# A change to a kernel

A Trainium2 kernel in Tile. Each change is traced through the code before it is run; then its result is given, and at the end why.

## The inputs

From the reference program:

~~~python
D_MODEL = 1024
BATCH = 1
SEQ = 512
DEPTH = 1
MEM_LEN = 256
ROPE_THETA = 10000.0
EPS = 1e-6
Q_BLOCK = 128
DSA_HEADS = 8
DSA_HEAD_DIM = 64
IDX_HEADS = 8
IDX_DIM = 64
TOPK_MAX = 256
MLA_HEADS = 8
MLA_NOPE = 64
MLA_ROPE = 32
MLA_QK = MLA_NOPE + MLA_ROPE
MLA_V = 64
MLA_Q_RANK = 256
MLA_KV_RANK = 128
MEM_HEADS = 4
MEM_HEAD_DIM = 64
N_GROUPS = 4
EXPERTS_PER_GROUP = 4
N_EXPERTS = N_GROUPS * EXPERTS_PER_GROUP
TOPK_IN_GROUP = 2
D_EXPERT = 256
DSA_WIDTH = DSA_HEADS * DSA_HEAD_DIM
MLA_WIDTH = MLA_HEADS * MLA_V
IN_SIZES = (DSA_WIDTH, DSA_HEAD_DIM, DSA_HEAD_DIM, IDX_HEADS * IDX_DIM, IDX_DIM, IDX_HEADS,
            MLA_Q_RANK, MLA_KV_RANK, MLA_ROPE, D_MODEL, D_MODEL)
IN_OFFSETS = tuple(int(v) for v in np.cumsum(IN_SIZES)[:-1])
N_IN = int(sum(IN_SIZES))
DEPTH_2 = 2
HEAD_DIM = 64
ROPE_DIM = HEAD_DIM // 4
ROPE_THETA_2 = 500000.0
FOX_HEADS = D_MODEL // (2 * HEAD_DIM)
NSA_HEADS = D_MODEL // (2 * HEAD_DIM)
NSA_KV_GROUPS = 2
CMP_BLOCK = 32
def setup_inputs(seed=0):
    out = dict(first_inputs(seed))
    for name, value in second_inputs(seed + 1).items():
        if name != "x":
            out[name + "_2"] = value
    return out
def setup_inputs(seed=0):
    import zlib
    import numpy as np
    out = dict(_drawn_inputs(seed))
    spreads = {}
    factors = {'dsa_q_norm_g': 8.0,
     'dsa_k_norm_g': 5.503,
     'mla_cq_norm_g': 7.129,
     'mla_ckv_norm_g': 7.236,
     'mla_q_norm_g': 8.0,
     'mla_k_norm_g': 7.876,
     'mem_x_norm_g': 5.473,
     'mem_q_norm_g': 7.843,
     'mem_k_norm_g': 8.0,
     'ev_cmp_pos_k_2': 200.0,
     'ev_cmp_pos_v_2': 78.064,
     'od_lambda_2': 8.0,
     'od_subln_g_2': 200.0,
     'moe_norm_g': 7.529,
     'moe_expert_bias': 8.0,
     'sandwich_g_2': 3.141,
     'mem_norm_g_2': 20.501}
    for name, (base, spread) in spreads.items():
        noise = np.random.default_rng([zlib.crc32(name.encode()), seed]).standard_normal(out[name].shape)
        drawn = base * np.exp(spread * noise) if base else spread * noise
        out[name] = __import__('jax').numpy.asarray(drawn.astype(out[name].dtype))
    for name, factor in factors.items():
        out[name] = (out[name] * factor).astype(out[name].dtype)
    return out
~~~

## The kernel

This version passes the check below. Parts that the changes do not touch are left out, as marked.

~~~python
import math
from contextlib import ExitStack
import numpy as np
import concourse.bass as bass
import concourse.tile as tile
from concourse import mybir
from concourse._compat import with_exitstack
F32 = mybir.dt.float32
F32R = mybir.dt.float32r
I32 = mybir.dt.int32
AF = mybir.ActivationFunctionType
OP = mybir.AluOpType
AX = mybir.AxisListType
PSUM = bass.MemoryType.PSUM
T = 512
D = 1024
EPS = 1e-6
NEG = -1e30
PICKED = -3e38
LAM_INIT = 0.8 - 0.6 * math.exp(-0.3)
FFN_GROUPS = (8, 8, 6)
NEXP = 16
SLOTS = 512
def kt(w):
    return w.reshape(w.shape[0] // 128, 128, w.shape[1]).transpose(1, 0, 2)
def ftile(w, j, n=1):
    p = kt(w)
    return np.concatenate([p[:, :, (j + i) * 128:(j + i + 1) * 128].reshape(128, -1) for i in range(n)], axis=1)
def kcols(w, k, groups):
    r = w[k * 128:(k + 1) * 128]
    return np.concatenate([r[:, a:b] for a, b in groups], axis=1)
IN1 = ((640, 1152), (1152, 1216), (512, 576), (576, 640), (1608, 1640), (1480, 1608), (1216, 1224))
IN2 = ((0, 512), (1224, 1480))
EV1 = ((0, 1024),)
EV2 = ((1024, 1536), (2056, 2312), (1536, 1544), (2824, 2848))
EV3 = ((1544, 2056), (2312, 2824))
def chunk_plan():
    p = []
    def add(key, cols, f):
        if isinstance(key[0], tuple):
            key = key[0] + key[1:]
        p.append((key, cols, f))
    def kouter(key, name, l, groups, ks=8):
        n = sum(b - a for a, b in groups)
        for k in range(ks):
            add((key, k), n, lambda a, k=k: kcols(a[name][l], k, groups))
    def tiles(key, name, l, j0, j1, per=1, off=0, k=8):
        for j in range(j0, j1, per):
            add((key, j), per * k * 128, lambda a, j=j: ftile(a[name][l][:, off:], j, per))
    def rows(key, names, l, n, per, cols):
        for c in range(n):
            def f(a, c=c):
                ws = [a[x][l] for x in names]
                w = np.concatenate(ws, axis=1)
                return kt(w)[:, c * per:(c + 1) * per].reshape(128, -1)
            add((key, c), per * cols, f)
    kouter('in1', 'w_in', 0, IN1)
    kouter('in2', 'w_in', 0, IN2)
    tiles('gd', 'w_in', 0, 0, 8, off=1640)
    tiles('gm', 'w_in', 0, 0, 8, off=2664)
    for k in range(2):
        add(('uq', k), 768, lambda a, k=k: kcols(a['mla_w_uq'][0], k, ((0, 768),)))
    def ukv(a):
        w = a['mla_w_ukv'][0].reshape(128, 8, 2, 64)
        return w.transpose(0, 2, 1, 3).reshape(128, 1024)
    add(('ukv', 0), 1024, ukv)
    def brd(a, j):
        w = a['w_branch_dsa'][0].reshape(2, 4, 64, D).transpose(1, 0, 2, 3).reshape(512, D)
        return ftile(w, j, 2)
    for j in range(0, 8, 2):
        add(('brd', j), 1024, lambda a, j=j: brd(a, j))
    rows('mkv', ('mem_w_kv',), 0, 4, 2, 512)
    tiles('brm', 'w_branch_mla', 0, 0, 8, per=2, k=4)
    tiles('wout', 'w_out', 0, 0, 8)
    rows('mq', ('mem_w_q',), 0, 2, 4, 256)
    tiles('mo', 'mem_w_o', 0, 0, 8, per=4, k=2)
    for e in range(NEXP + 1):
        if e < NEXP:
            for c in range(4):
                def gu(a, e=e, c=c):
                    w = np.concatenate([a['moe_w_gate'][0][e], a['moe_w_up'][0][e]], axis=1)
                    return kt(w)[:, 2 * c:2 * c + 2].reshape(128, 1024)
                add(('eg', e, c), 1024, gu)
        if e > 0:
            for c in range(2):
                add(('ed', e - 1, c), 1024, lambda a, e=e - 1, c=c: a['moe_w_down'][0][e][c * 128:(c + 1) * 128])
    kouter('ev1', 'ev_w_in_2', 0, EV1)
    kouter('ev2', 'ev_w_in_2', 0, EV2)
    kouter('ev3', 'ev_w_in_2', 0, EV3)
    for kvi, n in enumerate(('ev_cmp_w1_k_2', 'ev_cmp_w1_v_2')):
        for c in range(2):
            add(('cw1', kvi, c), 1024, lambda a, n=n, c=c: kt(a[n][0])[:, 8 * c:8 * c + 8].reshape(128, 1024))
    for l in range(2):
        if l == 0:
            tiles('evo', 'ev_w_out_2', 0, 0, 8)
        else:
            for r in range(3):
                kouter('od%d' % (r + 1), 'od_w_in_2', 0, ((1024 * r, 1024 * r + 1024),))
            tiles('odo', 'od_w_out_2', 0, 0, 8)
        rows(('kv2', l), ('ca_wk_2', 'ca_wv_2'), l, 4, 2, 512)
        rows(('cq2', l), ('ca_wq_2',), l, 2, 4, 256)
        tiles(('co2', l), 'ca_wo_2', l, 0, 8, per=4, k=2)
        f0 = 0
        for gi, nf in enumerate(FFN_GROUPS):
            for f in range(f0, f0 + nf):
                add(('fg', l, f), 1024, lambda a, l=l, f=f: ftile(a['ffn_wg_2'][l], f))
                add(('fu', l, f), 1024, lambda a, l=l, f=f: ftile(a['ffn_wu_2'][l], f))
            for j in range(8):
                add(('fd', l, gi, j), nf * 128,
                    lambda a, l=l, j=j, f0=f0, nf=nf: ftile(a['ffn_wd_2'][l][f0 * 128:(f0 + nf) * 128], j))
            f0 += nf
    return p
WHOLE = ('cw1',)
PCOL = {}
CMOE = {}
EVC = {}
BROW = {}
CST = {}
def layout_sizes():
    o = 0
    for n, w in (('g_attn', 8), ('g_memx', 8), ('g_mem', 8), ('g_moe', 8), ('g_cq', 2), ('g_ckv', 1),
                 ('sand', 96), ('g_mem2', 16), ('subln', 1)):
        PCOL[n] = (o, w)
        o += w
    PCOL['_'] = o
    o = 0
    for n, w in (('dsa_q', 64), ('dsa_k', 64), ('mla_q', 96), ('mla_k', 96), ('mem_q', 64), ('mem_k', 64)):
        BROW[n] = (o, w)
        o += w
    BROW['_'] = o
    o = 0
    for n, w in (('ident', 128), ('mask', 512), ('freq', 40)):
        CST[n] = (o, w)
        o += w
    CST['_'] = o
    o = 0
    for n, w in (('before', 128), ('ones', 128), ('iota', 16), ('base', 16), ('bias', 16), ('tok', 4)):
        CMOE[n] = (o, w)
        o += w
    CMOE['_'] = o
    o = 0
    for n, w in (('upto', 128), ('cmask', 128), ('pos', 32), ('w2k', 128), ('w2v', 64), ('fb', 8)):
        EVC[n] = (o, w)
        o += w
    EVC['_'] = o
layout_sizes()
def pack(a):
    a = {k: np.asarray(v) for k, v in a.items()}
    out = {}
    plan = chunk_plan()
    out['wall'] = np.concatenate([np.ascontiguousarray(f(a), dtype=np.float32).reshape(-1) for _, _, f in plan])
    x = a['x'][0]
    out['xT'] = np.ascontiguousarray(kt(x.T))
    out['xtok'] = np.ascontiguousarray(kt(x))
    for n, m in (('mem', a['mem'][0]), ('mem2', a['mem_2'][0])):
        out[n + 'T'] = np.ascontiguousarray(kt(m.T))
        out[n + 'tok'] = np.ascontiguousarray(kt(m))
    out['pos'] = np.ascontiguousarray(np.concatenate(
        [a['positions'][0].reshape(4, 128).T, a['positions_2'][0].reshape(4, 128).T], axis=1))
    def col(v):
        return v.reshape(-1, 128).T
    pc = [col(a['attn_norm_g'][0]), col(a['mem_x_norm_g'][0]), col(a['mem_norm_g'][0]), col(a['moe_norm_g'][0]),
          col(a['mla_cq_norm_g'][0]), col(a['mla_ckv_norm_g'][0]),
          col(a['sandwich_g_2'].reshape(-1)), col(a['mem_norm_g_2'].reshape(-1)), col(a['od_subln_g_2'][0])]
    out['pcol'] = np.ascontiguousarray(np.concatenate(pc, axis=1))
    out['brow'] = np.concatenate([a[n][0].reshape(-1) for n in (
        'dsa_q_norm_g', 'dsa_k_norm_g', 'mla_q_norm_g', 'mla_k_norm_g', 'mem_q_norm_g', 'mem_k_norm_g')])
    f1 = np.power(np.float64(10000.0), -(np.arange(32, dtype=np.float32) / np.float32(32)).astype(np.float64))
    f2 = np.power(np.float64(500000.0), -(np.arange(0, 16, 2, dtype=np.float32) / np.float32(16)).astype(np.float64))
    freq = np.concatenate([f1, f2]).astype(np.float32)
    i = np.arange(128)
    tri = np.where(i[None, :] <= i[:, None], 0.0, NEG).astype(np.float32)
    cst = [np.eye(128, dtype=np.float32), np.zeros((128, 384), np.float32), tri,
           np.broadcast_to(freq[None], (128, 40))]
    def row(v):
        return np.broadcast_to(np.asarray(v, np.float32)[None], (128, len(v)))
    out['cmoe'] = np.ascontiguousarray(np.concatenate([
        (i[:, None] < i[None, :]).astype(np.float32), np.ones((128, 128), np.float32), row(np.arange(16) - 64),
        row(np.arange(16) * SLOTS), row(a['moe_expert_bias'][0]), (i[:, None] + 128 * np.arange(4)).astype(np.float32)],
        axis=1))
    out['gmoe'] = np.ascontiguousarray(a['moe_norm_g'][0])
    out['wr'] = np.ascontiguousarray(kt(np.concatenate([a['moe_w_group'][0], a['moe_w_expert'][0]], axis=1)))
    q = i[:, None, None] + 128 * np.arange(4)[None, :, None]
    c = np.arange(32)[None, None, :]
    cmask = np.where((c < 31) & (16 * c + 31 <= q), 0.0, NEG).astype(np.float32).reshape(128, 128)
    w2k = a['ev_cmp_w2_k_2'][0]
    out['evc'] = np.ascontiguousarray(np.concatenate([
        (i[:, None] <= i[None, :]).astype(np.float32), cmask,
        a['ev_cmp_pos_k_2'][0].reshape(16, 128).T, a['ev_cmp_pos_v_2'][0].reshape(16, 128).T,
        w2k, w2k, a['ev_cmp_w2_v_2'][0], row(a['ev_fox_fbias_2'][0])], axis=1))
    out['lam'] = np.ascontiguousarray(a['od_lambda_2'][0].reshape(-1))
    tab = np.zeros((NEXP * SLOTS, 4), np.int32)
    tab[:, 1] = T + np.arange(NEXP * SLOTS) % 128
    out['table'] = tab.view(np.float32)
    out['cst'] = np.ascontiguousarray(np.concatenate(cst, axis=1).astype(np.float32))
    return out
@with_exitstack
def body(ctx: ExitStack, tc: tile.TileContext, io, dbg=None):
    nc = tc.nc
    V, A, G, PE, SP = nc.vector, nc.scalar, nc.gpsimd, nc.tensor, nc.sync
    big = ctx.enter_context(tc.tile_pool(name="big", bufs=16))
    pt = ctx.enter_context(tc.tile_pool(name="pt", bufs=21))
    wpool = ctx.enter_context(tc.tile_pool(name="wp", bufs=4))
    small = ctx.enter_context(tc.tile_pool(name="small", bufs=1))
    const = ctx.enter_context(tc.tile_pool(name="const", bufs=1))
    dram = ctx.enter_context(tc.tile_pool(name="dram", bufs=1, space=bass.MemoryType.DRAM))
    psum = ctx.enter_context(tc.tile_pool(name="ps", bufs=8, space=PSUM))
    ctx.enter_context(tc.manual_schedule())
    def q4(name, shape=(128, 2048), dt=F32):
        return big.tile(list(shape), dt, name=name, tag="q4")
    def tl(name, shape=(128, 512), dt=F32):
        return pt.tile(list(shape), dt, name=name, tag="t")
    def sm(name, n, dt=F32):
        assert n <= 64
        return small.tile([128, n], dt, name=name, tag="s" if n <= 8 else "m", bufs=32 if n <= 8 else 7)
    def bank(shape=(128, 512), dt=F32):
        return psum.tile(list(shape), dt, name="bank", tag="b")
    def f32(ap):
        return ap.bitcast(F32)
    def drain(gen):
        for _ in gen or ():
            pass
    def dbg_stop(name):
        if dbg is None or dbg.get('stop') != name:
            return False
        for j in range(8):
            SP.dma_start(io['out_0'][:, j], X(j))
        return True
    cst = const.tile([128, CST['_']], F32, name="cst")
    pcol = const.tile([128, PCOL['_']], F32, name="pcol")
    brow = const.tile([128, BROW['_']], F32, name="brow")
    posi = const.tile([128, 8], I32, name="posi")
    ones = const.tile([128, 1], F32, name="ones")
    def cs(n):
        o, w = CST[n]
        return cst[:, o:o + w]
    def pc(n, i=0):
        o, _ = PCOL[n]
        return pcol[:, o + i:o + i + 1]
    def br(n):
        o, w = BROW[n]
        return brow[:, o:o + w]
    ident = cs('ident')
    identr = const.tile([128, 128], F32R, name="identr")
    def mask(qt):
        m = cs('mask')
        return m[:, 384 - 128 * qt:512]
    plan = chunk_plan()
    offs = np.cumsum([0] + [128 * c for _, c, _ in plan])
    AHEAD, SPLIT = 2, 1
    ws = {'dma': 0, 'split': 0, 'pos': 0}
    raws, his, los = {}, {}, {}
    def w_dma(i):
        key, c, _ = plan[i]
        raws[i] = wpool.tile([128, c], F32, name="wraw", tag="raw", bufs=3)
        src = bass.AP(tensor=io['wall'].tensor, offset=io['wall'].offset + int(offs[i]), ap=[[c, 128], [1, c]])
        SP.dma_start(raws[i], src)
    def w_split(i):
        c = plan[i][1]
        his[i] = wpool.tile([128, c], F32R, name="whi", tag="hi", bufs=2)
        A.activation(his[i], raws[i], AF.Copy)
        los[i] = wpool.tile([128, c], F32R, name="wlo", tag="lo", bufs=2)
        V.tensor_sub(los[i], raws.pop(i), f32(his[i]))
    def prefetch(upto):
        while ws['dma'] < min(upto, len(plan)):
            w_dma(ws['dma'])
            ws['dma'] += 1
    def weight(*key):
        i = ws['pos']
        assert plan[i][0] == key, (plan[i][0], key)
        ws['pos'] += 1
        prefetch(i + AHEAD + 1)
        while ws['split'] < min(i + SPLIT + 1, len(plan)):
            if plan[ws['split']][0][0] not in WHOLE:
                w_split(ws['split'])
            ws['split'] += 1
        return his.pop(i), los.pop(i)
    def weight_raw(*key):
        i = ws['pos']
        assert plan[i][0] == key and key[0] in WHOLE, (plan[i][0], key)
        ws['pos'] += 1
        prefetch(i + AHEAD + 1)
        ws['split'] = max(ws['split'], i + 1)
        return raws.pop(i)
    state = {'act': None}
    def lnexp():
        if state['act'] != 'lnexp':
            A.preload_act_table_set('natural_log_exp_and_others')
            state['act'] = 'lnexp'
    def tables(name):
        state['act'] = name
    def rstd(ss, n, dim, eps=EPS):
        lnexp()
        v = sm("rv", n)
        V.tensor_scalar(v, ss, 1.0 / dim, eps, op0=OP.mult, op1=OP.add)
        y = sm("ry", n)
        A.activation(y, v, AF.Ln)
        A.activation(y, y, AF.Exp, scale=-0.5)
        u = sm("ru", n)
        V.tensor_mul(u, y, y)
        V.scalar_tensor_tensor(u, u, -0.5, v, op0=OP.mult, op1=OP.mult)
        r = sm("rr", n)
        V.scalar_tensor_tensor(r, u, 1.5, y, op0=OP.add, op1=OP.mult)
        return r
    def bcast_rows(r, n=4):
        b = bank()
        for i in range(n):
            PE.transpose(b[:, i * 128:(i + 1) * 128], r[:, i:i + 1].to_broadcast([128, 128]), ident)
        R = tl("R")
        A.activation(R[:, :n * 128], b[:, :n * 128], AF.Copy)
        return R
    def mm3(out, sh, sl, mh, ml, start, stop):
        PE.matmul(out, sh, mh, start=start, stop=False)
        PE.matmul(out, sh, ml, start=False, stop=False)
        PE.matmul(out, sl, mh, start=False, stop=stop)
    def split_to(hi, lo, src, scale=None):
        if scale is None:
            A.activation(hi, src, AF.Copy)
            V.tensor_sub(lo, src, f32(hi))
        else:
            A.activation(hi, src, AF.Copy, scale=scale)
            V.scalar_tensor_tensor(lo, src, scale, f32(hi), op0=OP.mult, op1=OP.subtract)
    def proj_tok(keys, groups, HH, HL, evac, ntt=4, nk=8, per=1, ncols=None, hook=None):
        banks = {(tt, g): bank() for tt in range(ntt) for g in range(len(groups))}
        for k in range(nk):
            if k % per == 0:
                wh, wl = weight(*keys[k // per])
            o = (k % per) * (ncols or 0)
            for tt in range(ntt):
                sh, sl = HH(k)[:, tt * 128:(tt + 1) * 128], HL(k)[:, tt * 128:(tt + 1) * 128]
                for g, (c, n) in enumerate(groups):
                    PE.matmul(banks[tt, g][:, :n], sh, wh[:, o + c:o + c + n], start=(k == 0), stop=False)
                    PE.matmul(banks[tt, g][:, :n], sh, wl[:, o + c:o + c + n], start=False, stop=False)
                for g, (c, n) in enumerate(groups):
                    PE.matmul(banks[tt, g][:, :n], sl, wh[:, o + c:o + c + n], start=False, stop=(k == nk - 1))
                if k == nk - 1:
                    if tt == 0:
                        drain(hook)
                    evac(tt, [banks[tt, g][:, :n] for g, (c, n) in enumerate(groups)])
            if hook is not None:
                next(hook, None)
    def proj_feat(out, wh, wl, HH, HL, nk=8, cols=slice(None), w0=0, start=True, stop=True):
        for k in range(nk):
            o = w0 + k * 128
            mm3(out, wh[:, o:o + 128], wl[:, o:o + 128], HH(k)[:, cols], HL(k)[:, cols],
                start and k == 0, stop and k == nk - 1)
    def attention(units, la=3):
        n = len(units)
        for s in range(n + la + 4):
            u = s - la - 3
            if 0 <= u < n:
                for f in units[u].get('after', ()):
                    f()
            u = s - la - 1
            if 0 <= u < n:
                U = units[u]
                w = U['w']
                V.tensor_sub(U['ptl'], U['tb'][:, :w].rearrange("p (a b) -> p a b", b=128), f32(U['pth']))
                U['tb'] = None
            u = s - la
            if 0 <= u < n:
                U = units[u]
                w = U['w']
                tb = bank()
                for j in range(w // 128):
                    PE.transpose(tb[:, j * 128:(j + 1) * 128], U['p'][:, j * 128:(j + 1) * 128], ident)
                U['pth'], U['ptl'] = U['dest']()
                A.activation(U['pth'], tb[:, :w].rearrange("p (a b) -> p a b", b=128), AF.Copy)
                U['tb'] = tb
                U['p'] = None
            u = s - 1
            if 0 <= u < n:
                U = units[u]
                U['norm'](U)
            for i in (range(3) if s == 0 else (s + 2,)):
                if i < n:
                    for f in units[i].get('pre', ()):
                        f()
            if s < n:
                U = units[s]
                w = U['w']
                U['st'] = sm("st", 8)
                for m, key in enumerate(('s', 's2')):
                    if key not in U:
                        continue
                    b = bank()
                    ops = U[key]()
                    for i, (l, r) in enumerate(ops):
                        PE.matmul(b[:, :w], l, r, start=(i == 0), stop=(i == len(ops) - 1))
                    p = U['p2' if m else 'p'] = tl("p")
                    mx, l = U['st'][:, 2 * m:2 * m + 1], U['st'][:, 2 * m + 1:2 * m + 2]
                    V.tensor_tensor_reduce(p[:, :w], b[:, :w], U['mask'](), -U['scale'], 3e38, OP.add, OP.min, mx)
                    A.activation(p[:, :w], p[:, :w], AF.Exp, bias=mx, scale=-1.0, accum_out=l)
            yield
    def pt_tiles(H, shape):
        if 'pt' not in H:
            H['pt'] = [q4("pt", shape, F32R) for _ in range(2)]
        return H['pt']
    def softmax_norm(U):
        st, w = U['st'], U['w']
        V.reciprocal(st[:, 4:5], st[:, 1:2])
        G.tensor_scalar(U['p'][:, :w], U['p'][:, :w], st[:, 4:5], 0.0, op0=OP.mult, op1=OP.add)
    def causal_dest(PTh, PTl, qt):
        a = 128 * qt
        e = a + 384 * qt + 128
        def v(t):
            if qt == 0:
                return t[:, None, a:a + 128]
            return bass.AP(tensor=t.tensor, offset=t.offset + a, ap=[list(t.ap[0]), [384, qt + 1], [1, 128]])
        return v(PTh), v(PTl)
    def pv_causal(b, Vh, Vl, PTh, PTl, first, last):
        for kb in range(4):
            n = 512 - 128 * kb
            mh, ml = PTh[:, 512 * kb:512 * kb + n], PTl[:, 512 * kb:512 * kb + n]
            mm3(b[:, 128 * kb:], Vh(kb), Vl(kb), mh, ml, first and kb == 0, last and kb == 3)
    SP.dma_start(pcol, io['pcol'])
    x0 = [q4("x0", (128, 4, 512)) for _ in range(2)]
    for k in range(8):
        SP.dma_start(x0[k // 4][:, k % 4], io['xT'][:, k])
        if k < 3:
            prefetch(k + 1)
    SP.dma_start(cst, io['cst'])
    A.activation(identr, ident, AF.Copy)
    SP.dma_start(posi, io['pos'])
    xt = [q4("xt", (128, 2, 1024)) for _ in range(2)]
    for i in range(2):
        SP.dma_start(xt[i], io['xtok'][:, 2 * i:2 * i + 2])
    b0 = io['brow']
    SP.dma_start(brow, bass.AP(tensor=b0.tensor, offset=b0.offset, ap=[[0, 128], [1, BROW['_']]]))
    lnexp()
    V.memset(ones, 1.0)
    def new_h():
        HH = [q4("hh", (128, 4, 512), F32R) for _ in range(2)]
        HL = [q4("hl", (128, 4, 512), F32R) for _ in range(2)]
        return (lambda k: HH[k // 4][:, k % 4]), (lambda k: HL[k // 4][:, k % 4])
    HH, HL = new_h()
    w_split(0)
    ws['split'] = 1
    for k in range(8):
        split_to(HH(k), HL(k), x0[k // 4][:, k % 4], pc('g_attn', k))
    def tok_rstd(xt, n, name):
        ssx = sm("ssx", n)
        scr = q4("scr", (128, 1024))
        for tt in range(n):
            A.activation(scr, xt(tt), AF.Square, accum_out=ssx[:, tt:tt + 1])
        return rstd(ssx, n, D)
    def sincos(ang, nfree, phase, out):
        kk = tl("kk", (128, 256))
        w = kk[:, :nfree]
        V.tensor_scalar(w, ang, 1.0 / (2 * math.pi), phase / (2 * math.pi), op0=OP.mult, op1=OP.add)
        V.tensor_scalar(w, w, 12582912.0, None, op0=OP.add)
        V.tensor_scalar(w, w, -12582912.0, None, op0=OP.add)
        c1 = 6.28125
        c2 = float(np.float32(np.floor((2 * math.pi - c1) * 2 ** 22) / 2 ** 22))
        c3 = 2 * math.pi - c1 - c2
        V.scalar_tensor_tensor(out, w, -c1, ang, op0=OP.mult, op1=OP.add)
        V.scalar_tensor_tensor(out, w, -c2, out, op0=OP.mult, op1=OP.add)
        V.scalar_tensor_tensor(out, w, -c3, out, op0=OP.mult, op1=OP.add)
        lim = 3.1415925
        if phase:
            V.tensor_scalar(out, out, phase, lim, op0=OP.add, op1=OP.min)
        else:
# ... lines 463 to 465 left out
    def swap_halves(dst, src, S, half, nh):
        V.tensor_mul(dst[..., :half], src[..., half:2 * half], S[..., :half])
        V.tensor_mul(dst[..., half:2 * half], src[..., :half], S[..., half:])
    cos2 = const.tile([128, 4, 16], F32, name="cos2")
    sin2 = const.tile([128, 4, 16], F32, name="sin2")
    tabs = {}
    r1 = {}
    def prelude():
# ... lines 474 to 500 left out
        for n in ('dsa_q', 'dsa_k'):
            g = br(n)
            CS = tl("CS" + n, (128, 4, 128))
            C, S = CS[:, :, :64], CS[:, :, 64:]
# ... lines 505 to 508 left out
        for n in ('mla_q', 'mla_k'):
            g = br(n)
            CS = tl("CS" + n, (128, 4, 128))
            C, S = CS[:, :, :96], CS[:, :, 96:]
# ... lines 513 to 524 left out
    IK, DK, DV, KPE, CKV, IW = (slice(a, b) for a, b in
                                ((0, 64), (64, 128), (128, 192), (192, 224), (224, 352), (352, 360)))
    def ev1(tt, bs):
        r = r1['r'][:, tt:tt + 1]
        A.activation(qi[:, tt], bs[0], AF.Copy, scale=r)
        V.tensor_scalar(g2[:, tt], bs[1], r, None, op0=OP.mult)
# ... lines 531 to 538 left out
    def rope64(t, tt, C, S, nh, bc):
        a = tl("ra", (128, nh, 64))
        Cb = C[:, tt, None, :].to_broadcast([128, nh, 64]) if bc else C
        Sb = S[:, tt, None, :].to_broadcast([128, nh, 64]) if bc else S
        G.tensor_mul(a, t, Cb)
        b = tl("rb", (128, nh, 64))
        swap_halves(b, t, Sb, 32, nh)
        V.tensor_add(t, a, b)
    def ev2(tt, bs):
        A.activation(qa[:, tt], bs[0], AF.Copy, scale=r1[:, tt:tt + 1])
        V.tensor_scalar(cq[tt], bs[1], r1[:, tt:tt + 1], None, op0=OP.mult)
    def key_stack(src, K, nt=4):
        kd = tl("kd", (128, nt, 128))
        G.tensor_scalar(kd[:, :, :64], src, 1.0, 0.0, op0=OP.mult, op1=OP.add)
        G.tensor_scalar(kd[:, :, 64:], src, 1.0, 0.0, op0=OP.mult, op1=OP.add)
        b = bank()
        for tt in range(nt):
            PE.transpose(b[:, tt * 128:(tt + 1) * 128], kd[:, tt], ident)
        split_to(K[0], K[1], b[:, :nt * 128])
    def query_stack(Q, src, n):
        qs = tl("qs", (128, n, 128), F32R)
        A.activation(qs[:, :, :64], src, AF.Copy)
        V.tensor_sub(qs[:, :, 64:], src, f32(qs[:, :, :64]))
        b = bank()
        for i in range(n):
            PE.transpose(b.bitcast(F32R)[:, i * 128:(i + 1) * 128], qs[:, i], identr)
        A.activation(Q, b[:, :n * 128], AF.Copy)
    KI = [tl("ki1", dt=F32R), tl("ki2", dt=F32R)]
    KA = [tl("ka1", dt=F32R), tl("ka2", dt=F32R)]
# ... lines 568 to 599 left out
    VA = [va[:, 0], va[:, 1]]
# ... lines 601 to 620 left out
    def latents():
        CQ = q4("cqT", (128, 4, 512), F32R)
        CK = [tl("ckT", dt=F32R) for _ in range(2)]
# ... lines 624 to 633 left out
    def index_scores():
        groups = [(t, hg) for t in (1, 2, 3) for hg in range(2)]
        Qs = {}
        def prep(i):
            t, hg = groups[i]
            Qs[i] = tl("qit", (128, 4, 128), F32R)
            query_stack(Qs[i].rearrange("p a b -> p (a b)"),
                        qi[:, t, hg * 256:(hg + 1) * 256].rearrange("p (h d) -> p h d", d=64), 4)
        prep(0)
        for i, (t, hg) in enumerate(groups):
# ... lines 644 to 648 left out
            Q = Qs.pop(i)
# ... lines 650 to 663 left out
    def topk_rounds(qt):
        w = 128 * (qt + 1)
        s_ = sc[qt]
        for i in range(16):
            m8 = sm("m8", 8)
            V.max(m8, s_[:, :w])
            V.match_replace(s_[:, :w], m8, s_[:, :w], PICKED)
            if i == 15:
                V.tensor_scalar(s_[:, :w], s_[:, :w], -2e38, NEG, op0=OP.is_gt, op1=OP.mult)
            yield
# ... lines 674 to 692 left out
    OA = [q4("oa", (128, 4, 512), F32R) for _ in range(2)]
    def dsa_units():
        us = []
        for qt in range(4):
            ob = {}
            for hg in range(2):
                Q = {}
                def prep(qt=qt, hg=hg, Q=Q):
                    Q['t'] = tl("qt", (128, 4, 128), F32R)
                    query_stack(Q['t'].rearrange("p a b -> p (a b)"),
                                qa[:, qt, hg * 256:(hg + 1) * 256].rearrange("p (h d) -> p h d", d=64), 4)
                def pv(qt=qt, hg=hg, Q=Q, ob=ob):
                    if hg == 0:
                        ob['b'] = bank()
                    b = ob['b']
                    sl = slice(0, 128) if hg == 0 else slice(64, 192)
                    for kb in range(qt + 1):
                        mm3(b, VA[0][:, kb, sl], VA[1][:, kb, sl], Q['pt'][0][:, kb], Q['pt'][1][:, kb],
                            hg == 0 and kb == 0, hg == 1 and kb == qt)
                    if hg == 1:
                        bv = b.rearrange("p (h q) -> p h q", q=128)
                        o = [OA[i][:, :, qt * 128:(qt + 1) * 128] for i in range(2)]
                        split_to(o[0], o[1], bv)
# ... lines 716 to 727 left out
    def chain(*gens):
        for g in gens:
            yield from g
# ... lines 731 to 746 left out
    CQ, CK = latents()
    mq = [q4("mq", (128, 4, 4, 96)) for _ in range(2)]
    mk = [q4("mk", (128, 4, 4, 96)) for _ in range(2)]
    VM = [q4("vm", (128, 4, 512), F32R) for _ in range(2)]
    def evk(tt, bs):
        for a in range(2):
            A.activation(mk[a][:, tt, :, :64], bs[0][:, a * 256:(a + 1) * 256].rearrange("p (h d) -> p h d", d=64),
                         AF.Copy)
            G.tensor_copy(mk[a][:, tt, :, 64:], kpe[:, tt, None, :].to_broadcast([128, 4, 32]))
        split_to(VM[0][:, tt], VM[1][:, tt], bs[1])
    def evq(tt, bs):
        A.activation(mq[0][:, tt].rearrange("p h d -> p (h d)"), bs[0], AF.Copy)
        V.tensor_copy(mq[1][:, tt].rearrange("p h d -> p (h d)"), bs[1])
# ... lines 760 to 762 left out
    def mla_norm(a):
# ... lines 764 to 774 left out
        for tt in range(4):
            for i, (t, n) in enumerate(((mq[a], 'mla_q'), (mk[a], 'mla_k'))):
                C, S = tabs[n]
# ... lines 778 to 784 left out
    def branch_dsa():
        for j in range(8):
            if j % 2 == 0:
                wh, wl = weight('brd', j)
            b = bank()
            proj_feat(b, wh, wl, lambda k: OA[0][:, k], lambda k: OA[1][:, k], nk=4, w0=(j % 2) * 512)
            g = gates['gd', j]
            V.scalar_tensor_tensor(g, g, 1.0, b, op0=OP.add, op1=OP.mult)
            yield
# ... lines 794 to 798 left out
    OB = [q4("ob", (128, 4, 512), F32R) for _ in range(2)]
    def head_units(nh, prep, s_ops, pv, scale, norm=softmax_norm):
        us = []
        for h in range(nh):
            H = {}
            def pre(h=h, H=H):
                prep(h, H)
# ... lines 806 to 816 left out
    def mla_prep(h, H):
        for n, src in (('q', mq), ('k', mk)):
            b = bank()
            for tt in range(4):
                PE.transpose(b[:96, tt * 128:(tt + 1) * 128], src[h // 4][:, tt, h % 4], ident)
            H[n] = [tl("m" + n, dt=F32R) for _ in range(2)]
            split_to(H[n][0][:96], H[n][1][:96], b[:96])
    def mla_s(h, H, qt, w):
        q = [t[:96, qt * 128:(qt + 1) * 128] for t in H['q']]
        k = [t[:96, :w] for t in H['k']]
        return [(q[0], k[0]), (q[0], k[1]), (q[1], k[0])]
    def mla_pv(h, H):
        b = bank()
        c = (h // 2) * 128
        pv_causal(b, lambda kb: VM[0][:, kb, c:c + 128], lambda kb: VM[1][:, kb, c:c + 128],
                  H['pt'][0], H['pt'][1], True, True)
        p = slice((h % 2) * 64, (h % 2) * 64 + 64)
        split_to(OB[0][p, h // 2], OB[1][p, h // 2], b[p])
# ... lines 835 to 858 left out
        def ev(tt, bs):
            A.activation(kk[:, tt], bs[0][:, :256], AF.Copy, scale=r[:, tt:tt + 1])
            v = bs[0][:, 256:].rearrange("p (a b d) -> p a b d", a=2, b=2)
            d = [vp[:, i, tt].rearrange("p a (c d) -> p a c d", d=64)[:, :, 0:3:2] for i in range(2)]
            for a in range(2):
                split_to(d[0][:, a], d[1][:, a], v[:, a], r[:, tt:tt + 1])
# ... lines 865 to 874 left out
    def head_norm(t, n, g):
        ss = sm("hn", 4 * n)
        for tt in range(n):
            s_ = tl("sqh", (128, 4, 64))
            A.activation(s_, t[:, tt].rearrange("p (h d) -> p h d", d=64), AF.Square)
            V.tensor_reduce(ss[:, 4 * tt:4 * tt + 4], s_, axis=AX.X, op=OP.add)
        r = rstd(ss, 4 * n, 64)
        for tt in range(n):
            x = t[:, tt].rearrange("p (h d) -> p h d", d=64)
            V.tensor_mul(x, x, r[:, 4 * tt:4 * tt + 4, None].to_broadcast([128, 4, 64]))
            G.tensor_mul(x, x, br(g)[:, None, :].to_broadcast([128, 4, 64]))
    mkv = mem_kv('mem', [('mkv', c) for c in range(4)], lambda k: pc('g_mem', k), 'mem_k')
    drain(mkv)
    MH, ML = new_h()
# ... lines 889 to 901 left out
    def X(j):
        return xs[j // 4][:, j % 4]
    class Stat:
        def __init__(self):
            self.acc = None
        def add(self, src):
            if self.acc is None:
                self.acc = tl("acc")
                A.activation(self.acc, src, AF.Square)
            else:
                s_ = tl("sqs")
                A.activation(s_, src, AF.Square)
                G.tensor_add(self.acc, self.acc, s_)
        def rstd(self):
            b = bank()
            for tt in range(4):
                PE.matmul(b[:, tt:tt + 1], self.acc[:, tt * 128:(tt + 1) * 128], ones, start=True, stop=True)
            s_ = sm("ssb", 4)
            V.tensor_copy(s_, b[:, :4])
            return rstd(s_, 4, D)
# ... lines 922 to 937 left out
    H = new_h()
# ... lines 939 to 941 left out
    def cross_attention(name, qkeys, okey, H, st, qnorm, gain, Hn, each=None, finish=None):
        qc = q4("qc", (128, 4, 256))
        rr = {}
        def ev(tt, bs):
            if tt == 0:
                rr['r'] = st.rstd()
            A.activation(qc[:, tt], bs[0], AF.Copy, scale=rr['r'][:, tt:tt + 1])
# ... lines 949 to 952 left out
        OC = q4("oc", (128, 2, 2, 512), F32R)
        us = []
        ob = {}
        for h in range(4):
            S = {}
            def pre(h=h, S=S):
                S['q'] = tl("qt", (128, 4, 128), F32R)
                query_stack(S['q'].rearrange("p a b -> p (a b)"), qc[:, :, h * 64:(h + 1) * 64], 4)
            def pv(h=h, S=S):
                i, odd = h // 2, h % 2
                if not odd:
                    ob['b'] = bank()
                b = ob['b']
                sl = slice(64, 192) if odd else slice(0, 128)
                for kb in range(2):
                    mm3(b, vp[:, 0, kb, i, sl], vp[:, 1, kb, i, sl], S['pt'][0][:, kb], S['pt'][1][:, kb],
                        odd == 0 and kb == 0, odd == 1 and kb == 1)
                if odd:
                    split_to(OC[:, 0, i], OC[:, 1, i], b)
# ... lines 972 to 982 left out
        OH, OL = (lambda k: OC[:, 0, k]), (lambda k: OC[:, 1, k])
# ... lines 984 to 990 left out
    def mc(n):
        o, w = CMOE[n]
        return cm[:, o:o + w]
# ... lines 994 to 996 left out
    hx = dram.tile([T, D], F32, name="hx")
    yx = dram.tile([T + 128, D], F32, name="yx")
    table = dram.tile([NEXP * SLOTS, 4], F32, name="table")
# ... lines 1000 to 1024 left out
    L = tl("L", (128, 4, 20))
# ... lines 1026 to 1028 left out
    def b3(ap, n):
        return ap[:, :, None].to_broadcast([128, ap.shape[1], n])
    def rowc(n, k=4):
        return mc(n)[:, None, :].to_broadcast([128, k, mc(n).shape[1]])
    def red(out, src, op):
        V.tensor_reduce(out, src, axis=AX.X, op=op)
    def first_of(eq, out, low, width):
        t = tl("fo", (128, 4, width))
        V.tensor_mul(t, eq, mc('iota')[:, None, :width].to_broadcast([128, 4, width]))
        red(low, t, OP.min)
        V.tensor_tensor(out, mc('iota')[:, None, :width].to_broadcast([128, 4, width]), b3(low, width),
                        op=OP.is_equal)
    def tile3(name, w):
        return tl(name, (128, 4, w))
# ... lines 1043 to 1069 left out
    for c in range(2):
        red(mx, s16, OP.max)
        o1 = tile3("o1", 16)
        V.tensor_tensor(o1, s16, b3(mx, 16), op=OP.is_equal)
        lo = sm("lo", 4)
        first_of(o1, o1, lo, 16)
        if c == 0:
            V.scalar_tensor_tensor(s16, o1, NEG, s16, op0=OP.mult, op1=OP.add)
# ... lines 1078 to 1083 left out
    M = tl("M", (128, 4, 16), F32R)
# ... lines 1085 to 1088 left out
    before, allones = tri[:, 0], tri[:, 1]
# ... lines 1090 to 1101 left out
    slot = sm("slot", 8)
# ... lines 1103 to 1130 left out
    def load_slots(j):
        s_ = tl("slots", (128, NEXP, 4))
        SP.dma_start(s_, table.rearrange("(e j p) w -> j p e w", j=SLOTS // 128, p=128)[j])
        return s_
    def expert_parts(sl, wfun):
        S = {}
        def gather(e):
            S[e] = {}
            g = S[e]['g'] = q4("gath", (128, D))
            G.indirect_dma_start(out=g, out_offset=None, in_=hx,
                                 in_offset=bass.IndirectOffsetOnAxis(ap=sl[:, e, 0:1].bitcast(I32), axis=0))
        def turn(e):
            h = S[e]['h'] = q4("ht", (128, 2, 8, 128), F32R)
            g = S[e].pop('g')
            for i in range(2):
                b = bank()
                for k in range(4):
                    PE.transpose(b[:, k * 128:(k + 1) * 128], g[:, (4 * i + k) * 128:(4 * i + k + 1) * 128], ident)
                split_to(h[:, 0, 4 * i:4 * i + 4], h[:, 1, 4 * i:4 * i + 4], b.rearrange("p (k t) -> p k t", t=128))
# ... lines 1150 to 1199 left out
    def weight_again(*key):
        i = where[key]
        c = plan[i][1]
        raw = q4("wraw", (128, c))
        SP.dma_start(raw, bass.AP(tensor=io['wall'].tensor, offset=io['wall'].offset + int(offs[i]),
                                  ap=[[c, 128], [1, c]]))
        hi, lo = q4("whi", (128, c), F32R), q4("wlo", (128, c), F32R)
        split_to(hi, lo, raw)
        return hi, lo
    n_most = nc.values_load(mosti[0:1, 0:1], min_val=0, max_val=2 * T)
    with tc.If(n_most > 128):
# ... lines 1211 to 1216 left out
    H = new_h()
# ... lines 1218 to 1227 left out
    def sand(l, i, j):
        return pc('sand', (6 * l + i) * 8 + j)
    def rope16(x, tt, nh):
        v = x[:, :, :16]
        C = cos2[:, tt, None, :].to_broadcast([128, nh, 16])
        S = sin2[:, tt, None, :].to_broadcast([128, nh, 16])
        b = tl("rb2", (128, nh, 16))
        swap_halves(b, v, S, 8, nh)
        G.tensor_mul(v, v, C)
        V.tensor_add(v, v, b)
    def heads(t):
        return t.rearrange("p (h d) -> p h d", d=64)
    def guarded_norm(U):
        st, w = U['st'], U['w']
        G.tensor_scalar(st[:, 1:2], st[:, 1:2], 1e-30, 0.0, op0=OP.max, op1=OP.add)
        V.reciprocal(st[:, 4:5], st[:, 1:2])
        G.tensor_scalar(U['p'][:, :w], U['p'][:, :w], st[:, 4:5], U.get('gate', 0.0), op0=OP.mult,
                        op1=OP.mult if 'gate' in U else OP.add)
    def out_to_y(key, OH, OL, nk, per):
        y = [q4("y", (128, 4, 512)) for _ in range(2)]
        st = Stat()
        for j in range(8):
            if j % per == 0:
                wh, wl = weight(*key, j)
            b = bank()
            proj_feat(b, wh, wl, OH, OL, nk=nk, w0=(j % per) * nk * 128)
            A.activation(y[j // 4][:, j % 4], b, AF.Copy)
            st.add(b)
        return y, st
    def sandwich(y, st, l, i, nxt):
        R = bcast_rows(st.rstd())
        st2 = Stat()
        H = new_h() if nxt is not None else None
# ... lines 1261 to 1270 left out
    xspill = dram.tile([128, 8, 512], F32, name="xspill")
    def spill():
        for i in range(2):
            SP.dma_start(xspill[:, 4 * i:4 * i + 4], xs[i])
    def unspill():
        for i in range(2):
            xs[i] = q4("x", (128, 4, 512))
            SP.dma_start(xs[i], xspill[:, 4 * i:4 * i + 4])
    def even_attention(H, st):
        rr = {}
        def rcol(tt):
            return rr['r'][:, tt:tt + 1]
        fq = q4("fq", (128, 4, 512))
        fk = q4("fk", (128, 4, 512))
        def e1(tt, bs):
            if tt == 0:
                A.activation(fq[:, tt], bs[0], AF.Copy)
                V.tensor_copy(fk[:, tt], bs[1])
                rr['r'] = st.rstd()
                G.tensor_scalar(fq[:, tt], fq[:, tt], rcol(tt), 0.0, op0=OP.mult, op1=OP.add)
                V.tensor_scalar(fk[:, tt], fk[:, tt], rcol(tt), None, op0=OP.mult)
                return
            A.activation(fq[:, tt], bs[0], AF.Copy, scale=rcol(tt))
            V.tensor_scalar(fk[:, tt], bs[1], rcol(tt), None, op0=OP.mult)
# ... lines 1295 to 1297 left out
        def ec(n):
            o, w = EVC[n]
            return c2[:, o:o + w]
        cmpx = [tl("cmpx", (128, 4, 128)) for _ in range(2)]
        fg = tl("fg", (128, 4, 32))
        FV = [q4("fv", (128, 4, 512), F32R) for _ in range(2)]
        def e2(tt, bs):
            split_to(FV[0][:, tt], FV[1][:, tt], bs[0], rcol(tt))
            for a in range(2):
                V.tensor_scalar(cmpx[a][:, tt], bs[1][:, a * 128:(a + 1) * 128], rcol(tt), None, op0=OP.mult)
            V.tensor_scalar(fg[:, tt], bs[1][:, 256:], rcol(tt), None, op0=OP.mult)
        proj_tok([('ev2', k) for k in range(8)], ((0, 512), (512, 288)), H[0], H[1], e2)
        dqk = q4("dqk", (128, 2, 2, 512), F32R)
        DQ, DK = dqk[:, 0], dqk[:, 1]
# ... lines 1312 to 1350 left out
        def e3(tt, bs):
            A.activation(nq[:, tt], bs[0], AF.Copy, scale=rcol(tt))
            V.tensor_scalar(kvt[:, tt].rearrange("p a c -> p (a c)"), bs[1], rcol(tt), None, op0=OP.mult)
        gates = tl("gates", (128, 4, 24))
        def between():
            for tt in range(4):
                rope16(heads(cmpx[0][:, tt]), tt, 2)
            A.activation(gates, fg[:, :, 8:], AF.Exp, scale=-1.0)
            V.tensor_scalar(gates, gates, 1.0, None, op0=OP.add)
            V.reciprocal(gates, gates)
            yield
        proj_tok([('ev3', k) for k in range(8)], ((0, 512), (512, 512)), H[0], H[1], e3, hook=between())
        drain(decay())
        OF = [q4("of", (128, 4, 512), F32R) for _ in range(2)]
        ON = {}
        def fox_prep(h, S):
            S['q'] = tl("qt", (128, 4, 128), F32R)
            query_stack(S['q'].rearrange("p a b -> p (a b)"), fq[:, :, h * 64:(h + 1) * 64], 4)
            S['k'] = [tl("k1", dt=F32R), tl("k2", dt=F32R)]
            key_stack(fk[:, :, h * 64:(h + 1) * 64], S['k'])
        def fox_s(h, S, qt, w):
            p = slice(32 * (h % 4), 32 * (h % 4) + 4)
            return [(S['q'][:, qt], S['k'][0][:, :w]), (S['q'][:, qt], S['k'][1][:, :w]),
                    (DQ[p, h // 4, qt * 128:(qt + 1) * 128], DK[p, h // 4, :w])]
        ob = {}
        def fox_pv(h, S):
            b = bank()
            c = (h // 2) * 128
            pv_causal(b, lambda kb: FV[0][:, kb, c:c + 128], lambda kb: FV[1][:, kb, c:c + 128],
                      S['pt'][0], S['pt'][1], True, True)
            p = slice((h % 2) * 64, (h % 2) * 64 + 64)
            split_to(OF[0][p, h // 2], OF[1][p, h // 2], b[p])
        KS, NV = {}, {}
        def nsa_keys():
            for tt in range(4):
                rope16(heads(nq[:, tt]), tt, 8)
                yield
                for a in (0, 2):
                    rope16(heads(kvt[:, tt, a]), tt, 2)
                yield
            for n, a in (('s', 0), ('w', 2)):
                KS[n] = q4("ks" + n, (128, 2, 2, 512), F32R)
                for g in range(2):
                    key_stack(kvt[:, :, a, g * 64:(g + 1) * 64], (KS[n][:, g, 0], KS[n][:, g, 1]))
                    yield
        def nsa_values():
            for n, a in (('s', 1), ('w', 3)):
                nv = q4("nv", (128, 2, 4, 2, 2, 64), F32R)
                NV[n] = [nv[:, i].rearrange("p k g c d -> p k g (c d)") for i in range(2)]
                s = kvt[:, :, a].rearrange("p t (g d) -> p t g d", d=64)
                for c in range(2):
                    A.activation(nv[:, 0, :, :, c], s, AF.Copy)
                    V.tensor_sub(nv[:, 1, :, :, c], s, f32(nv[:, 0, :, :, c]))
                    yield
        CM = {}
# ... lines 1406 to 1455 left out
        def nsa_units():
            us = []
            for h in range(8):
                g = h // 4
                S = {}
                def pre(h=h, g=g, S=S):
                    S['q'] = tl("qt", (128, 4, 128), F32R)
                    query_stack(S['q'].rearrange("p a b -> p (a b)"), nq[:, :, h * 64:(h + 1) * 64], 4)
# ... lines 1464 to 1477 left out
                def cmp_norm(h=h, S=S):
                    z, m = S['z'], S['m']
                    V.tensor_reduce(m[:, 4:8], z, axis=AX.X, op=OP.add)
                    V.tensor_scalar(m[:, 4:8], m[:, 4:8], 1e-30, None, op0=OP.max)
                    V.reciprocal(m[:, 4:8], m[:, 4:8])
                    V.tensor_mul(m[:, 4:8], m[:, 4:8], gates[:, :, 3 * h])
                    G.tensor_mul(z, z, b3(m[:, 4:8], 32))
                def cmp_turn(S=S):
                    b = bank()
                    for qt in range(4):
                        PE.transpose(b[:32, qt * 128:(qt + 1) * 128], S['z'][:, qt], ident)
                    S['c'] = [tl("pc", dt=F32R) for _ in range(2)]
                    split_to(S['c'][0][:32], S['c'][1][:32], b[:32])
                def pv(n, h=h, g=g, S=S):
                    if n == 's':
                        S['b'] = bank()
                    b = S['b']
                    pt_ = S[n]['pt']
                    pv_causal(b, lambda kb: NV[n][0][:, kb, g], lambda kb: NV[n][1][:, kb, g], pt_[0], pt_[1],
                              n == 's', False)
                    if n == 'w':
                        c = S['c']
                        mm3(b, CM['v'][0][:32, g], CM['v'][1][:32, g], c[0][:32], c[1][:32], False, True)
                        p = slice((h % 2) * 64, (h % 2) * 64 + 64)
                        split_to(ON['h'][p, h // 2], ON['l'][p, h // 2], b[p])
# ... lines 1503 to 1534 left out
    def odd_attention(H, st):
        rr = {}
        def rcol(tt):
            return rr['r'][:, tt:tt + 1]
        QD = [q4("qd", (128, 4, 512)) for _ in range(2)]
# ... lines 1540 to 1553 left out
        KD = [q4("kd", (128, 4, 512)) for _ in range(2)]
        def ropes(ts):
            for tt in range(4):
                for t in ts:
                    rope16(heads(t[:, tt]), tt, 8)
                yield
        def o2(tt, bs):
            for a in range(2):
                if a:
                    V.tensor_scalar(KD[a][:, tt], bs[a], rcol(tt), None, op0=OP.mult)
                else:
                    A.activation(KD[a][:, tt], bs[a], AF.Copy, scale=rcol(tt))
        proj_tok([('od2', k) for k in range(8)], ((0, 512), (512, 512)), H[0], H[1], o2, hook=ropes(QD))
        VD = [[q4("vd", (128, 4, 512), F32R) for _ in range(2)] for _ in range(2)]
        def o3(tt, bs):
            for a in range(2):
                split_to(VD[0][a][:, tt], VD[1][a][:, tt], bs[a], rcol(tt))
        lam = sm("lam", 4)
        def lambdas():
            lp = tl("lp", (128, 4, 64))
            a = io['lam']
            SP.dma_start(lp, bass.AP(tensor=a.tensor, offset=a.offset, ap=[[0, 128], [64, 4], [1, 64]]))
            t = tl("lpm", (128, 2, 64))
            V.tensor_mul(t, lp[:, 0:4:2], lp[:, 1:4:2])
            V.tensor_reduce(lam[:, :2], t, axis=AX.X, op=OP.add)
            lnexp()
            A.activation(lam[:, :2], lam[:, :2], AF.Exp)
            V.tensor_sub(lam[:, 2:3], lam[:, 1:2], lam[:, 0:1])
            V.tensor_scalar(lam[:, 3:4], lam[:, 2:3], -LAM_INIT, None, op0=OP.add)
            yield
        proj_tok([('od3', k) for k in range(8)], ((0, 512), (512, 512)), H[0], H[1], o3,
                 hook=chain(ropes(KD), lambdas()))
        OD = {}
        fin = {}
        def finish_half(a):
            ss, O = fin.pop(a)
            s_ = sm("sd", 16)
            V.tensor_copy(s_, ss[:, :16])
            r = rstd(s_, 16, 128)
            OD[a] = [q4("od", (128, 4, 512), F32R) for _ in range(2)]
            gcol = sm("gcol", 1)
            V.tensor_scalar(gcol, pc('subln'), 1.0 - LAM_INIT, None, op0=OP.mult)
            for h in range(4):
                R = bcast_rows(r[:, 4 * h:4 * h + 4])
                V.tensor_mul(O[:, h], O[:, h], R)
                split_to(OD[a][0][:, h], OD[a][1][:, h], O[:, h], gcol)
        def diff_norm(U):
            st, w = U['st'], U['w']
            G.tensor_scalar(st[:, 1:4:2], st[:, 1:4:2], 1e-30, 0.0, op0=OP.max, op1=OP.add)
            V.reciprocal(st[:, 4:6], st[:, 1:4:2])
            V.tensor_mul(st[:, 5:6], st[:, 5:6], lam[:, 3:4])
            G.tensor_scalar(U['p'][:, :w], U['p'][:, :w], st[:, 4:5], 0.0, op0=OP.mult, op1=OP.add)
            V.scalar_tensor_tensor(U['p'][:, :w], U['p2'][:, :w], st[:, 5:6], U['p'][:, :w], op0=OP.mult, op1=OP.add)
            U['p2'] = None
        def d_prep(h, S):
            a, c = h // 4, (h % 4) * 128
            S['q'], S['k'] = [], []
            for m in range(2):
                s = slice(c + 64 * m, c + 64 * m + 64)
                q = tl("qt", (128, 4, 128), F32R)
                query_stack(q.rearrange("p a b -> p (a b)"), QD[a][:, :, s], 4)
                k = [tl("k1", dt=F32R), tl("k2", dt=F32R)]
                key_stack(KD[a][:, :, s], k)
                S['q'].append(q)
                S['k'].append(k)
        def d_s(h, S, qt, w, m=0):
            return [(S['q'][m][:, qt], S['k'][m][i][:, :w]) for i in range(2)]
        def d_pv(h, S):
            a, c = h // 4, (h % 4) * 128
            b = bank()
            pv_causal(b, lambda kb: VD[0][a][:, kb, c:c + 128], lambda kb: VD[1][a][:, kb, c:c + 128],
                      S['pt'][0], S['pt'][1], True, True)
            if a not in fin:
                fin[a] = (bank(), q4("o", (128, 4, 512)))
# ... lines 1628 to 1641 left out
    def ffn(l, H, st):
        R = bcast_rows(st.rstd())
# ... lines 1644 to 1682 left out
    for l in range(2):
        spill()
        if l == 0:
            OH, OL = even_attention(H, st)
            y, st = out_to_y(('evo',), OH, OL, 8, 1)
        else:
            OH, OL = odd_attention(H, st)
# ... lines 1690 to 1704 left out
def build(arrays, outs, dbg=None):
    import concourse.bacc as bacc
    nc = bacc.Bacc("TRN2", target_bir_lowering=False, num_devices=1)
    io = {}
    for n, a in arrays.items():
        io[n] = nc.dram_tensor("in_" + n, a.shape, mybir.dt.from_np(a.dtype), kind="ExternalInput").ap()
    for n, s in outs.items():
        io[n] = nc.dram_tensor(n, s, F32, kind="ExternalOutput").ap()
    with tile.TileContext(nc) as tc:
        body(tc, io, dbg)
    return nc
def kernel(**inputs):
    from concourse.bass_utils import run_bass_kernel_spmd
    arrays = pack(inputs)
    nc = build(arrays, {'out_0': (128, 8, 512)})
    r = run_bass_kernel_spmd(nc, [{"in_" + n: a for n, a in arrays.items()}], core_ids=[0])
    o = np.asarray(r.results[0]['out_0'])
    return np.ascontiguousarray(o.transpose(2, 1, 0).reshape(1, T, D))
~~~

## The check

Each version is built for the chip and then run in the instruction-level simulator with its race detector on. The run must end, and the outputs must be finite and agree with the reference within bounds. A version can fail by a data race, a semaphore race, a deadlock, NaN or inf, wrong values, a read of memory that it has not written, or a refusal by the build. The simulator fills memory that was never written with NaN and refuses most reads of bytes that still belong to an earlier tile. Tile gives a tile its slot at its first write; tiles of one tag take their slots in the order in which the code first writes them, while other ready work may be reordered; a deadlock over slots is found when the kernel is built. The race detector takes semaphore waits and drains, with what follows from them, as order. Queue order serves between TensorE's matmuls and transposes, except in the row-tile case below; on another engine it does not order a compute instruction's write after an earlier compute instruction's read, whatever the distance. It also counts as data races, when nothing orders them, two engines on one PSUM bank and 32-partition quadrant, reads included; two matmuls from different row tiles of one tiling mode into one bank and quadrant; and two Pool instructions in which different Q7 cores both read or both write the same 16 partitions, the cores being counted from each operand's start partition. A wait on an engine's compute instruction covers its earlier compute instructions. Most reads of SBUF or PSUM bytes last written under another tensor's name are refused, padding included.

## Change 1, to the kernel above

~~~diff
--- before.py
+++ after.py
@@ -199,7 +199,7 @@
     nc = tc.nc
     V, A, G, PE, SP = nc.vector, nc.scalar, nc.gpsimd, nc.tensor, nc.sync
     big = ctx.enter_context(tc.tile_pool(name="big", bufs=16))
-    pt = ctx.enter_context(tc.tile_pool(name="pt", bufs=21))
+    pt = ctx.enter_context(tc.tile_pool(name="pt", bufs=19))
     wpool = ctx.enter_context(tc.tile_pool(name="wp", bufs=4))
     small = ctx.enter_context(tc.tile_pool(name="small", bufs=1))
     const = ctx.enter_context(tc.tile_pool(name="const", bufs=1))
@@ -252,14 +252,14 @@
     raws, his, los = {}, {}, {}
     def w_dma(i):
         key, c, _ = plan[i]
-        raws[i] = wpool.tile([128, c], F32, name="wraw", tag="raw", bufs=3)
+        raws[i] = wpool.tile([128, c], F32, name="wraw", tag="raw", bufs=2)
         src = bass.AP(tensor=io['wall'].tensor, offset=io['wall'].offset + int(offs[i]), ap=[[c, 128], [1, c]])
         SP.dma_start(raws[i], src)
     def w_split(i):
         c = plan[i][1]
-        his[i] = wpool.tile([128, c], F32R, name="whi", tag="hi", bufs=2)
+        his[i] = wpool.tile([128, c], F32R, name="whi", tag="hi", bufs=3)
         A.activation(his[i], raws[i], AF.Copy)
-        los[i] = wpool.tile([128, c], F32R, name="wlo", tag="lo", bufs=2)
+        los[i] = wpool.tile([128, c], F32R, name="wlo", tag="lo", bufs=3)
         V.tensor_sub(los[i], raws.pop(i), f32(his[i]))
     def prefetch(upto):
         while ws['dma'] < min(upto, len(plan)):
~~~

### Trace

1. The hunks, in order.
 - Pool `pt`, tag `t`: 21 slots become 19. This is the tag of every `tl(...)` tile.
 - `w_dma`: tag `raw` goes from 3 slots to 2.
 - `w_split`: tags `hi` and `lo` go from 2 slots to 3 each.
 - No shape, index, PSUM bank, hand-written semaphore or instruction changes.

2. Space. A `t` slot is 512 fp32 = 2048 B per partition, so two fewer free 4096 B. The widest chunk in `chunk_plan` is 1024 columns (`in1` 872, `in2` 768, `ev2` 800, `fd` at most 8*128), so a weight slot is 4096 B. `raw` frees 4096 B, and `hi` and `lo` add 4096 B each. Net: -4096 - 4096 + 8192 = 0 B. No space refusal follows.

3. `hi` and `lo`. `weight(i)` splits through i+1 and returns chunk i. In written order chunks i and i+1 are live, so two slots suffice and the third only loosens waits. Values and operands stay the same. Closed by `while ws['split'] < min(i + SPLIT + 1, len(plan))`.

4. `raw`, steady state. Does `weight(i)` need three raw tiles? `prefetch(i + AHEAD + 1)` issues DMAs through i+2, before chunk i+1 is split. For i=10, raw 12 is loaded while raw 11 is unsplit. Raw 10 was already read by `w_split(10)` inside `weight(9)`, through both the ACT copy and the `V.tensor_sub`. Two raw tiles are live, so two slots suffice and the middle trips close. At the end, `min(upto, len(plan))` only shrinks the count.

5. `raw`, startup. The x0 loop runs
`SP.dma_start(x0[k // 4][:, k % 4], io['xT'][:, k])` and `if k < 3: prefetch(k + 1)`.
 - k=0 loads raw 0 into the first slot.
 - k=1 loads raw 1 into the second slot.
 - k=2 loads raw 2, which needs a third tile of the tag.
 Nothing has read raw 0 yet: `w_split(0)` is written only after the loop, after `cst`, `identr`, `posi`, `xt`, `brow` and `new_h()`. Three slots covered this exactly; two do not. Raw 2 must wait for the release of raw 0, and that release depends on both instructions of `w_split(0)`.

6. Can `w_split(0)` run while that DMA waits? The body enters `tc.manual_schedule()`, whose name points to the written order being kept.
 - SP holds raw 2's DMA, then x0 k=3..7, then `SP.dma_start(cst, io['cst'])`.
 - ACT holds `A.activation(identr, ident, AF.Copy)`, which reads `cst`, ahead of the `A.activation(his[i], raws[i], AF.Copy)` of chunk 0. The Trainium skill's PSUM page calls the ScalarE queue strict FIFO.
 - So raw 2's DMA waits for `w_split(0)`, which stands behind `identr`, which needs `cst`, which stands behind raw 2's DMA on SP. That is a cycle. If SP were free to issue the later loads first, this one would open, so its certainty rests on the written order being kept.

7. A second place is `weight_raw`, for the `cw1` chunks. The four are consecutive in the plan, at n..n+3.
 - `weight('ev3', 7)` at n-1 loads through n+1 and skips the split of n, since its key is in `WHOLE`.
 - `weight_raw` at n calls `prefetch(n + 3)`, which loads raw n+2 before returning `raws.pop(n)`.
 Raw n's readers can only come after that return, and raw n+1's come later still. Three tiles are live again against two slots, so the load of n+2 is written ahead of the reads that would free its slot. The reading lines in `compress` are left out, but they cannot precede the pop. This repeats the count of step 5, but not the chain of step 6.

8. `t` at 19 slots. Long-lived tiles (`KI`, `KA`, the `CS` tables) share the tag with attention temporaries. Several holders are in left-out blocks (`prelude`, `gate_tiles`, `mla_norm`, `d_pv`), so the peak cannot be formed. Too few slots here would also show as a slot cycle, but nothing printed proves one.

9. Could the reuse give stale data or a race instead? Tile releases a slot after all accessors of the old tile and orders the new write behind that, so a shortage appears as a wait and not as an overwrite. The `hi`/`lo` matmul operands keep their names and writers.

10. Weighing. The total is byte-neutral and the steady loop of `weight` fits two raw slots. The startup prefetch of three chunks ahead of the first split does not, and it is met first; `weight_raw` repeats the shortage. The forecast is a slot deadlock found when the kernel is built, at the third raw tile. The remaining doubt is how freely the scheduler may move SP loads past the blocked one.

Verdict before the run: it deadlocks (chance of passing: 8 in 100).

### Result

The version deadlocked.

~~~text
DeadlockException: Deadlock detected!
Tile wraw_93 (needed by I-94, InstDMACopy from kernel.py::257) is waiting for a slot of tag 'raw' of pool 'wp' (bufs=2); all of that tag's slots are held by wraw_87, wraw_90.
If the tiles on a line above must be live at the same time, raise bufs= for their tag or give some of them another tag.
  line 1719, in kernel: nc = build(arrays, {'out_0': (128, 8, 512)})
  line 1713, in build: with tile.TileContext(nc) as tc:
~~~

## Trying a fix

Steps 5 and 6 found this fault. Tag `raw` has `bufs=2`, held by `wraw_87` and `wraw_90`; `wraw_93` is the third startup chunk, needed by I-94 at line 257. The repair tried here matches the load distance to two slots at startup, in `weight_raw`, and in the first `weight` after `cw1`.

~~~diff
--- before.py
+++ after.py
@@ -248,5 +248,5 @@
     plan = chunk_plan()
     offs = np.cumsum([0] + [128 * c for _, c, _ in plan])
-    AHEAD, SPLIT = 2, 1
+    AHEAD, SPLIT = 1, 1
     ws = {'dma': 0, 'split': 0, 'pos': 0}
     raws, his, los = {}, {}, {}
@@ -418,5 +418,5 @@
     for k in range(8):
         SP.dma_start(x0[k // 4][:, k % 4], io['xT'][:, k])
-        if k < 3:
+        if k < 2:
             prefetch(k + 1)
     SP.dma_start(cst, io['cst'])
~~~

Startup loads raw 0 and 1 only. `weight(i)` then loads i+1 before splitting it, and `weight_raw(n)` holds n and n+1, so two slots suffice, also at the first `weight` after `cw1`. All slot counts of the change stay, so space stays neutral; `raw` back at 3 would add 4096 B to a nearly full SBUF. The remaining risk is tag `t` at 19 slots, whose peak rests on left-out lines and may show as a second deadlock. Chance of passing: 57 in 100.

The patched version passed the check.

The run confirms that the patched version, not run on a chip, builds and passes with two `raw` slots, three `hi` and `lo` slots and 19 `t` slots. The patch cures the fault at startup. It gives up one chunk of load distance: `weight(i)` now loads through i+1, not i+2. No run tested the `cw1` shortage alone, or the claim that SBUF is nearly full, which rests partly on left-out lines.

## Why change 1 failed

A tag must hold every tile that the written order keeps live at once, when the reads that would free a slot depend on work that stands behind the waiting load. For `raw` that is the chunks loaded before the oldest is read: `AHEAD + 1` at startup. The rule comes from the printed prefetch lines and from Tile's release of a slot after the old tile's last access. Before the change the third `raw` slot protected these lines. The message names the tag and its holders, but not the chain through `cst` and `identr`.

On a chip. The build stops while the instructions are being ordered, so no program exists and nothing reaches a chip.

The trace in hindsight. The forecast was right, and step 5 decided it by counting three prefetched raw tiles before `w_split(0)`. Step 6 rested on a reading of `tc.manual_schedule()`; the deadlock shows that the scheduler released no `raw` slot before the third load. The chain itself stays an inference from the written order. Step 7's second shortage follows from the printed lines, but only as a wait: no chain like that of step 6 closes there. It was not run alone, since the patched version's shorter distance removes both. Step 8 is now settled for the patched version: 19 slots of tag `t` are enough there. Step 4's claim for two slots at the old distance was not run.

To carry over. When a change cuts the slots of a prefetched tag, count the tiles loaded before the first reader at startup and at any chunk that skips the usual early split, not only in the steady loop.
